# A change to a kernel

A Trainium2 kernel in Tile. Each change is traced through the code before it is run; then its result is given, and at the end why.

## The inputs

From the reference program:

~~~python
D_MODEL = 1024
BATCH = 1
SEQ = 512
DEPTH = 2
N_MIXERS = 2
N_RET = (DEPTH + 1) // 2
N_LRU = DEPTH // 2
RET_HEADS = D_MODEL // 256
RET_DK = 256
RET_DV = 2 * RET_DK
RET_QK_W = RET_HEADS * RET_DK
RET_V_W = RET_HEADS * RET_DV
RET_CHUNK = 128
ROPE_BASE = 10000.0
LRU_WIDTH = 1536
LRU_BLOCK = 256
LRU_BLOCKS = LRU_WIDTH // LRU_BLOCK
LRU_CONV = 4
LRU_C = 8.0
D_FF = ((8 * D_MODEL // 3 + 255) // 256) * 256
NORM_EPS = 1e-6
kernel_name = "hybrid_retention_rglru_sandwich"
_drawn_inputs = setup_inputs
def setup_inputs(seed: int = 0) -> dict:
    key = jax.random.key(seed)
    ks = jax.random.split(key, 16)
    f32 = jnp.float32
    def normal(k, shape, fan_in):
        return jax.random.normal(k, shape, f32) * (fan_in ** -0.5)
    x = jax.random.normal(ks[0], (BATCH, SEQ, D_MODEL), f32)
    ret_w_in = normal(ks[1], (N_RET, D_MODEL, 2 * RET_QK_W + 2 * RET_V_W), D_MODEL)
    ret_w_out = normal(ks[2], (N_RET, RET_V_W, D_MODEL), RET_V_W)
    lru_w_in = normal(ks[3], (N_LRU, D_MODEL, 2 * LRU_WIDTH), D_MODEL)
    lru_conv_w = normal(ks[4], (N_LRU, LRU_CONV, LRU_WIDTH), LRU_CONV)
    lru_conv_b = 0.01 * jax.random.normal(ks[5], (N_LRU, LRU_WIDTH), f32)
    lru_gate_w = normal(ks[6], (N_LRU, 2, LRU_BLOCKS, LRU_BLOCK, LRU_BLOCK), LRU_BLOCK)
    lru_gate_b = 0.01 * jax.random.normal(ks[7], (N_LRU, 2, LRU_BLOCKS, LRU_BLOCK), f32)
    a0 = jax.random.uniform(ks[8], (N_LRU, LRU_WIDTH), f32, minval=0.9, maxval=0.999)
    lru_a_param = jnp.log(a0) - jnp.log1p(-a0)
    lru_w_out = normal(ks[9], (N_LRU, LRU_WIDTH, D_MODEL), LRU_WIDTH)
    norm_g = 1.0 + 0.02 * jax.random.normal(ks[10], (DEPTH, 4, D_MODEL), f32)
    ffn_w_in = normal(ks[11], (DEPTH, D_MODEL, 2 * D_FF), D_MODEL)
    ffn_w_out = normal(ks[12], (DEPTH, D_FF, D_MODEL), D_FF)
    return {"x": x, "ret_w_in": ret_w_in, "ret_w_out": ret_w_out,
            "lru_w_in": lru_w_in, "lru_conv_w": lru_conv_w, "lru_conv_b": lru_conv_b,
            "lru_gate_w": lru_gate_w, "lru_gate_b": lru_gate_b, "lru_a_param": lru_a_param,
            "lru_w_out": lru_w_out, "norm_g": norm_g,
            "ffn_w_in": ffn_w_in, "ffn_w_out": ffn_w_out}
def setup_inputs(seed=0):
    import zlib
    import numpy as np
    out = dict(_drawn_inputs(seed))
    spreads = {}
    factors = {'lru_gate_b': 22.854}
    for name, (base, spread) in spreads.items():
        noise = np.random.default_rng([zlib.crc32(name.encode()), seed]).standard_normal(out[name].shape)
        drawn = base * np.exp(spread * noise) if base else spread * noise
        out[name] = __import__('jax').numpy.asarray(drawn.astype(out[name].dtype))
    for name, factor in factors.items():
        out[name] = (out[name] * factor).astype(out[name].dtype)
    return out
~~~

## The kernel

This version passes the check below.

~~~python
import heapq
from contextlib import ExitStack
import numpy as np
import concourse.bass as bass
import concourse.tile as tile
from concourse import mybir
from concourse._compat import with_exitstack
F32 = mybir.dt.float32
F32R = mybir.dt.float32r
I32 = mybir.dt.int32
AF = mybir.ActivationFunctionType
ALU = mybir.AluOpType
P = 128
S = 512
D = 1024
KD = D // P
HEADS = 4
RW = 1536
NT = RW // P
NB = 6
DFF = 2816
KF = DFF // P
EPS = 1e-6
GAMMA_L0 = -5.0
HALVES = ((0, S // 2), (S // 2, S))
FIRST = 3
LRU_ORDER = [(s[:-1], int(s[-1])) for s in "y0 y1 y2 u0 u1 lg0 u2 lg1 u3 lg2 u4 lg3 y3 u5 lg4 y4 y5 lg5".split()]
BIG = 60
WRAW = 3
WBUF = 8
AHEAD = 3
ACC = 6
NS_PER_COL = 0.4224
W_SUM = 2500
W_SUM2 = 3000
W_R = 2600
class Later:
    def __init__(self):
        self.now, self.queue, self.n = 0.0, [], 0
    def after(self, ns, fn):
        heapq.heappush(self.queue, (self.now + ns, self.n, fn))
        self.n += 1
    def seq(self, *steps):
        steps[0]()
        if len(steps) > 1:
            self.after(steps[1], lambda: self.seq(*steps[2:]))
    def pop(self):
        due, _, fn = heapq.heappop(self.queue)
        self.now = max(self.now, due)
        fn()
    def step(self, ns):
        end = self.now + ns
        while self.queue and self.queue[0][0] <= end:
            self.pop()
        self.now = end
    def until(self, cond):
        while not cond():
            self.pop()
@with_exitstack
def trunk(ctx: ExitStack, tc: tile.TileContext, t: dict):
    nc = tc.nc
    act, dve, pool, pe = nc.scalar, nc.vector, nc.gpsimd, nc.tensor
    cp = ctx.enter_context(tc.tile_pool(name="cp", bufs=1))
    bp = ctx.enter_context(tc.tile_pool(name="bp", bufs=BIG))
    wp = ctx.enter_context(tc.tile_pool(name="wp", bufs=WBUF))
    sp = ctx.enter_context(tc.tile_pool(name="sp", bufs=2))
    pp = ctx.enter_context(tc.tile_pool(name="pp", bufs=ACC, space=bass.MemoryType.PSUM))
    later = Later()
    def big(name, dt=F32):
        return bp.tile([P, S], dt, tag="big", name=name)
    def acc(name):
        return pp.tile([P, S], F32, tag="acc", name=name)
    def aux(name):
        return pp.tile([P, S], F32, tag="aux", name=name, bufs=8 - ACC)
    order, where = [], {}
    def plan(name, w, K, uses=1):
        for c in range(0, K, 4):
            n = min(4, K - c)
            where[name, c] = len(order)
            order.append([f"{name}_{c}", w[:, c:c + n].rearrange("p k m -> p (k m)"), 256 * n, uses])
    def plan_flat(name, parts):
        for c, src in enumerate(parts):
            where[name, c] = len(order)
            order.append([f"{name}_{c}", src, 1024, 1])
    raws, parts = {}, {}
    st = {"raw": 0, "split": 0, "held": 0}
    def load():
        j = st["raw"]
        nm, src, cols, _ = order[j]
        raws[j] = wp.tile([P, 1024], F32, tag="raw", name=f"wr_{nm}", bufs=WRAW)
        nc.sync.dma_start(raws[j][:, :cols], src)
        st["raw"] += 1
    def load_ahead():
        while st["raw"] < min(st["split"] + WRAW, len(order)):
            load()
    def split_next():
        j = st["split"]
        nm, _, cols, _ = order[j]
        if st["raw"] == j:
            load()
        raw = raws.pop(j)
        hi = wp.tile([P, 1024], F32R, tag="whi", name=f"wh_{nm}")
        lo = wp.tile([P, 1024], F32R, tag="wlo", name=f"wl_{nm}")
        act.copy(hi[:, :cols], raw[:, :cols])
        dve.tensor_tensor(lo[:, :cols], raw[:, :cols], hi[:, :cols].bitcast(F32), op=ALU.subtract)
        parts[j] = hi, lo
        st["split"] += 1
        st["held"] += 1
    def advance(i):
        while st["split"] <= min(i + AHEAD, len(order) - 1) and st["held"] < WBUF:
            split_next()
            load_ahead()
    class Chunk:
        def __init__(self, name, c):
            self.i = where[name, c]
        def __enter__(self):
            advance(self.i)
            return parts[self.i]
        def __exit__(self, *_):
            order[self.i][3] -= 1
            if not order[self.i][3]:
                parts.pop(self.i)
                st["held"] -= 1
            later.after(W_SPLIT, lambda: advance(self.i))
    def mm3(out, l, r, first, last):
        (lh, ll), (rh, rl) = l, r
        pe.matmul(out, lhsT=lh, rhs=rh, start=first, stop=False)
        pe.matmul(out, lhsT=lh, rhs=rl, start=False, stop=False)
        pe.matmul(out, lhsT=ll, rhs=rh, start=False, stop=last)
        later.step(3 * out.shape[-1] * NS_PER_COL)
    def products(ps, name, K, X, a, b):
        for c in range(0, K, 4):
            with Chunk(name, c) as (hi, lo):
                for m in range(2):
                    for k in range(c, min(c + 4, K)):
                        later.until(lambda: X[k] is not None)
                        o = (k - c) * 256 + m * P
                        mm3(ps[m][:, a:b], (hi[:, o:o + P], lo[:, o:o + P]),
                            (X[k][0][:, a:b], X[k][1][:, a:b]), k == 0, k == K - 1)
    def group(name, X):
        ps = [acc(f"ps_{name}_{m}") for m in range(2)]
        products(ps, name, KD, X, 0, S)
        return ps
    def joint(names, pss, K, X, a, b):
        for c in range(0, K, 4):
            with ExitStack() as es:
                ws = [es.enter_context(Chunk(n, c)) for n in names]
                for k in range(c, min(c + 4, K)):
                    later.until(lambda: X[k] is not None)
                    for ps, (hi, lo) in zip(pss, ws):
                        for m in range(2):
                            o = (k - c) * 256 + m * P
                            mm3(ps[m][:, a:b], (hi[:, o:o + P], lo[:, o:o + P]),
                                (X[k][0][:, a:b], X[k][1][:, a:b]), k == 0, k == K - 1)
    def first_groups(names, pre):
        pss = [[acc(f"ps_{n}_{m}") for m in range(2)] for n in names]
        a, b = HALVES[0]
        later.until(lambda: pre.halves[0][0] is not None)
        joint(names, pss, KD, pre.halves[0], a, b)
        pre.scale(a, b, 2500)
        a, b = HALVES[1]
        for g, (ps, n) in enumerate(zip(pss, names)):
            products(ps, n, KD, pre.halves[1], a, b)
            if g == 0:
                pre.scale(a, b, 1500)
        return pss
    def split(src, name, put, ns=1200):
        hi, lo = big(f"{name}h", F32R), big(f"{name}l", F32R)
        act.copy(hi, src)
        def low():
            dve.tensor_tensor(lo, src, hi.bitcast(F32), op=ALU.subtract)
            put((hi, lo))
        later.after(ns, low)
    ident = cp.tile([P, P], F32, name="ident")
    ones_sq = cp.tile([P, P], F32, name="ones_sq")
    ng = cp.tile([P, 8, KD], F32, name="ng")
    warm = cp.tile([P, 1], F32, name="warm")
    def rchain(ssq, a, b, n, name, then, wait=2500):
        nt = (b - a) // P
        dgs = []
        def sums():
            ps = aux(f"st_{name}_{a}")
            for i in range(nt):
                pe.matmul(ps[:, i:i + 1], lhsT=ssq[:, a + i * P:a + (i + 1) * P], rhs=ones_sq[:, 0:1], start=True, stop=True)
            m = sp.tile([P, 4], F32, tag="m", name=f"m_{name}_{a}")[:, :nt]
            y = sp.tile([P, 4], F32, tag="y", name=f"y_{name}_{a}", bufs=4)[:, :nt]
            ti = sp.tile([P, 4], I32, tag="ti", name=f"ti_{name}_{a}")[:, :nt]
            tm = sp.tile([P, 4], F32, tag="tm", name=f"tm_{name}_{a}")[:, :nt]
            dve.tensor_scalar(out=m, in0=ps[:, :nt], scalar1=1.0 / n, scalar2=EPS, op0=ALU.mult, op1=ALU.add)
            dve.tensor_scalar(out=ti, in0=m.bitcast(I32), scalar1=1, scalar2=None, op0=ALU.logical_shift_right)
            dve.tensor_scalar(out=y.bitcast(I32), in0=ti, scalar1=-1, scalar2=0x5F3759DF, op0=ALU.mult, op1=ALU.add)
            dve.tensor_scalar(out=m, in0=m, scalar1=-0.5, scalar2=None, op0=ALU.mult)
            for _ in range(3):
                dve.tensor_tensor(tm, y, y, op=ALU.mult)
                dve.tensor_tensor(tm, tm, m, op=ALU.mult)
                dve.scalar_tensor_tensor(out=y, in0=tm, scalar=1.5, in1=y, op0=ALU.add, op1=ALU.mult)
            for i in range(nt):
                dg = sp.tile([P, P], F32, tag="dg", name=f"dg_{name}_{a}_{i}", bufs=4)
                dve.tensor_scalar(out=dg, in0=ident, scalar1=y[:, i:i + 1], scalar2=None, op0=ALU.mult)
                dgs.append(dg)
            later.after(W_R, lambda: spread(y))
        def spread(y):
            pr = aux(f"rb_{name}_{a}")
            for i in range(nt):
                pe.matmul(pr[:, i * P:(i + 1) * P], lhsT=ones_sq, rhs=dgs[i], start=True, stop=True)
            then(pr, y)
        later.after(wait, sums)
    class Pre:
        def __init__(self, gi, name):
            self.gi, self.name = gi, name
            self.tiles = [None] * KD
            self.halves = [[None] * KD, [None] * KD]
            self.there = self.scaled = 0
            self.cols = {}
            self.rb = self.ssq = None
        def high(self, j, x, a, b):
            if self.tiles[j] is None:
                self.tiles[j] = big(f"X{self.name}_{j}h", F32R), big(f"X{self.name}_{j}l", F32R)
            act.activation(self.tiles[j][0][:, a:b], x[:, a:b], AF.Copy, scale=ng[:, self.gi, j:j + 1])
        def low(self, j, x, a, b):
            hi, lo = self.tiles[j]
            dve.scalar_tensor_tensor(out=lo[:, a:b], in0=x[:, a:b], scalar=ng[:, self.gi, j:j + 1],
                                     in1=hi[:, a:b].bitcast(F32), op0=ALU.mult, op1=ALU.subtract)
            for i in range(2):
                if a <= HALVES[i][0] < b:
                    self.halves[i][j] = hi, lo
        def square(self, j, x, a, b, eng):
            if self.ssq is None:
                self.ssq = big(f"pssq_{self.name}")
            if j == 0:
                act.square(self.ssq[:, a:b], x[:, a:b])
                return
            sq = big(f"psq_{self.name}_{j}_{a}")
            act.square(sq[:, a:b], x[:, a:b])
            eng.tensor_tensor(self.ssq[:, a:b], self.ssq[:, a:b], sq[:, a:b], op=ALU.add)
        def scale(self, a, b, wait):
            def then(pr, y):
                if self.rb is None:
                    self.rb = big(f"rb_{self.name}")
                act.copy(self.rb[:, a:b], pr[:, :b - a])
                for i in range((b - a) // P):
                    self.cols[a // P + i] = y[:, i:i + 1]
                self.scaled += 1
            rchain(self.ssq, a, b, D, f"pre{self.name}", then, wait)
    def out_proj(name, K, H, gi, x_src, pre, out, joined=1):
        yg = [big(f"y{name}_{j}") for j in range(KD)]
        ssq = big(f"ssq_{name}")
        xs = [None] * KD
        def tile_done(j, ps, a, b):
            act.activation(yg[j][:, a:b], ps[:, a:b], AF.Copy, scale=ng[:, gi, j:j + 1])
            if j == 0:
                act.square(ssq[:, a:b], ps[:, a:b])
            else:
                sq = big(f"sq_{name}_{j}_{a}")
                act.square(sq[:, a:b], ps[:, a:b])
                later.after(0, lambda: dve.tensor_tensor(ssq[:, a:b], ssq[:, a:b], sq[:, a:b], op=ALU.add))
        def finish(a, b):
            def then(pr, _):
                def add(j):
                    if j < KD:
                        dve.tensor_tensor(yg[j][:, a:b], yg[j][:, a:b], pr[:, :b - a], op=ALU.mult)
                    if 0 < j <= KD:
                        y = yg[j - 1]
                        dve.tensor_tensor(y[:, a:b], y[:, a:b], xs[j - 1][:, a:b], op=ALU.add)
                        nc.sync.dma_start(out[(j - 1) * P:j * P, a:b], y[:, a:b])
                        if pre is not None:
                            pre.high(j - 1, y, a, b)
                            pre.square(j - 1, y, a, b, pool)
                    if j > 1 and pre is not None:
                        pre.low(j - 2, yg[j - 2], a, b)
                    if j <= KD:
                        later.after(STEP if pre is not None else 0, lambda: add(j + 1))
                    elif pre is not None:
                        pre.there += 1
                add(0)
            rchain(ssq, a, b, D, f"post{name}", then, W_SUM if not a else W_SUM2)
        names = [f"{name}{g}" for g in range(4)]
        pss = [[acc(f"ps_{n}_{m}") for m in range(2)] for n in names[:joined]]
        joint(names[:joined], pss, K, H, 0, S)
        for g in range(3):
            if g >= joined:
                pss.append([acc(f"ps_{names[g]}_{m}") for m in range(2)])
                products(pss[g], names[g], K, H, 0, S)
            for m in range(2):
                tile_done(2 * g + m, pss[g][m], 0, S)
        for j in range(KD):
            xs[j] = big(f"xr{name}_{j}")
            pool.dma_start(xs[j], x_src[j * P:(j + 1) * P])
        for a, b in HALVES:
            ps = [acc(f"ps_{names[3]}_{m}_{a}") for m in range(2)]
            products(ps, names[3], K, H, a, b)
            for m in range(2):
                tile_done(6 + m, ps[m], a, b)
            finish(a, b)
    for h in range(HEADS):
        plan(f"q{h}", t["w_q"][h], KD)
        plan(f"k{h}", t["w_k"][h], KD)
        plan_flat(f"v{h}", [t["w_v"][h][:, 2 * c:2 * c + 2].rearrange("p k m -> p (k m)") for c in range(4)])
        for g in range(2):
            plan(f"g{h}_{g}", t["w_g"][2 * h + g], KD)
    def plan_joint(names, ws, K, uses):
        for c in range(0, K, 4):
            n = min(4, K - c)
            for name, w in zip(names, ws):
                where[name, c] = len(order)
                order.append([f"{name}_{c}", w[:, c:c + n].rearrange("p k m -> p (k m)"), 256 * n, uses])
    def plan_out(name, w, K, joined=1):
        plan_joint([f"{name}{g}" for g in range(joined)], [w[g] for g in range(joined)], K, 1)
        for g in range(joined, 4):
            plan(f"{name}{g}", w[g], K, 2 if g == 3 else 1)
    def plan_ffn(layer):
        gs = range(FIRST)
        plan_joint([f"fi{layer}_{g}" for g in gs], [t["w_fi"][layer * KF + g] for g in gs], KD, 2)
        for g in range(FIRST, KF):
            plan(f"fi{layer}_{g}", t["w_fi"][layer * KF + g], KD)
        plan_out(f"fo{layer}_", t["w_fo"][4 * layer:4 * layer + 4], KF)
    plan_out("ro", t["w_ro"], 16)
    plan_ffn(0)
    plan_joint([f"y{g}" for g in range(FIRST)], [t["w_li"][g] for g in range(FIRST)], KD, 2)
    for kind, g in LRU_ORDER[FIRST:]:
        if kind == "lg":
            plan_flat(f"lg{g}", [t["w_lg"][g]])
        else:
            plan(f"{kind}{g}", t["w_li"][g + (NB if kind == "u" else 0)], KD)
    plan_out("lo", t["w_lo"], NT, 2)
    plan_ffn(1)
    pool.memset(warm, 0.0)
    act.activation(warm, warm, AF.Silu)
    pool.memset(ones_sq, 1.0)
    act.dma_start(ng, t["norm_g"])
    pre0 = Pre(0, "r")
    x0 = [big(f"x_{j}") for j in range(KD)]
    for j in range(KD):
        act.dma_start(x0[j], t["x"][j * P:(j + 1) * P])
        if j in (0, 2, 5):
            load()
    pool.dma_start(ident, t["ident"])
    cosr, sinr = big("cosr"), big("sinr")
    cos_raw, sin_raw = big("cos_raw"), big("sin_raw")
    pool.dma_start(cos_raw, t["cos"])
    pool.dma_start(sin_raw, t["sin"])
    for j in range(KD):
        pre0.high(j, x0[j], 0, S)
        if j in (0, 3):
            advance(-AHEAD + (0 if j == 0 else 1))
        pre0.low(j, x0[j], 0, S)
    for j in range(KD):
        pre0.square(j, x0[j], 0, S, dve)
    pre0.there = 2
    X = pre0.halves[0]
    pre0.scale(0, S, 8000)
    def rope(ps, name, put):
        a, b, c, d = (big(f"{name}_{z}") for z in "abcd")
        dve.tensor_tensor(a, ps[0], cosr, op=ALU.mult)
        dve.tensor_tensor(c, ps[0], sinr, op=ALU.mult)
        dve.tensor_tensor(b, ps[1], sinr, op=ALU.mult)
        dve.tensor_tensor(d, ps[1], cosr, op=ALU.mult)
        dve.tensor_tensor(a, a, b, op=ALU.subtract)
        dve.tensor_tensor(c, c, d, op=ALU.add)
        def parts_():
            split(a, f"{name}1", lambda z: put(0, z))
            split(c, f"{name}2", lambda z: put(1, z))
        later.after(3500, parts_)
    Hr = [None] * 16
    for h in range(HEADS):
        dec = sp.tile([P, 640], F32, tag="dec", name=f"dec_{h}", bufs=1)
        pool.dma_start(dec, t["decay"][h])
        q, k = [None, None], [None, None]
        psq = group(f"q{h}", X)
        if not h:
            later.until(lambda: pre0.scaled)
            dve.tensor_tensor(cosr, cos_raw, pre0.rb, op=ALU.mult)
            dve.tensor_tensor(sinr, sin_raw, pre0.rb, op=ALU.mult)
        rb = pre0.rb
        rope(psq, f"q{h}", q.__setitem__)
        rope(group(f"k{h}", X), f"k{h}", k.__setitem__)
        pv = [acc(f"pv{h}_{i}") for i in range(4)]
        for c in range(4):
            with Chunk(f"v{h}", c) as (hi, lo):
                for i in range(4):
                    for kk in range(2):
                        kt = 2 * c + kk
                        mm3(pv[i], (X[kt][0][:, i * P:(i + 1) * P], X[kt][1][:, i * P:(i + 1) * P]),
                            (hi[:, kk * 512:(kk + 1) * 512], lo[:, kk * 512:(kk + 1) * 512]), kt == 0, kt == KD - 1)
        V = [None] * 4
        def center(pv, V, h):
            vs = [big(f"vs{h}_{i}") for i in range(4)]
            sm = sp.tile([P, 4], F32, tag="sm", name=f"sm{h}")
            nm = sp.tile([P, 4], F32, tag="nm", name=f"nm{h}")
            vh = []
            def mean():
                dve.tensor_scalar(out=nm, in0=sm, scalar1=-1.0 / 512, scalar2=None, op0=ALU.mult)
                for i in range(4):
                    vh.append(big(f"v{h}_{i}h", F32R))
                    act.activation(vh[i], vs[i], AF.Identity, bias=nm[:, i:i + 1])
            def low():
                for i in range(4):
                    vl = big(f"v{h}_{i}l", F32R)
                    dve.scalar_tensor_tensor(out=vl, in0=vs[i], scalar=nm[:, i:i + 1], in1=vh[i].bitcast(F32), op0=ALU.add, op1=ALU.subtract)
                    V[i] = vh[i], vl
            for i in range(4):
                act.activation(vs[i], pv[i], AF.Copy, scale=pre0.cols[i], accum_out=sm[:, i:i + 1])
            later.seq(lambda: None, 2800, mean, 1500, low)
        center(pv, V, h)
        later.until(lambda: None not in q + k)
        Sc = [None] * 4
        sh = [big(f"s{h}_{i}h", F32R) for i in range(3)]
        sl = [big(f"s{h}_{i}l", F32R) for i in range(3)]
        for i in range(4):
            q0 = min(i * P, 256)
            n = S - q0
            ps = acc(f"psc{h}_{i}")
            for d in range(2):
                mm3(ps[:, :n], (k[d][0][:, i * P:(i + 1) * P], k[d][1][:, i * P:(i + 1) * P]),
                    (q[d][0][:, q0:], q[d][1][:, q0:]), d == 0, d == 1)
            def weigh(i=i, q0=q0, n=n, ps=ps, Sc=Sc, dec=dec):
                sf = big(f"sf{h}_{i}")
                d0 = P + q0 - i * P
                dve.tensor_tensor(sf[:, :n], ps[:, :n], dec[:, d0:d0 + n], op=ALU.mult)
                o = 256 if i == 3 else 0
                hi, lo = sh[min(i, 2)][:, o:o + n], sl[min(i, 2)][:, o:o + n]
                def low():
                    dve.tensor_tensor(lo, sf[:, :n], hi.bitcast(F32), op=ALU.subtract)
                    Sc[i] = hi, lo, q0, n
                later.seq(lambda: None, 800, lambda: act.copy(hi, sf[:, :n]), 900, low)
            weigh()
        sg = []
        for g in range(2):
            for m, ps in enumerate(group(f"g{h}_{g}", X)):
                gr = big(f"sg{h}_{2 * g + m}")
                dve.tensor_tensor(gr, ps, rb, op=ALU.mult)
                sg.append(gr)
                later.after(700 * (m + 1), lambda gr=gr: act.activation(gr, gr, AF.Silu))
            if h == HEADS - 1:
                for i in range(6 * g, 6 * g + 6):
                    split(Hr[i], f"Hr{i}", lambda z, i=i: Hr.__setitem__(i, z))
        later.until(lambda: None not in V + Sc)
        og = [big(f"og{h}_{e}") for e in range(4)]
        ssq = big(f"ossq{h}")
        for e in range(4):
            ps = acc(f"pav{h}_{e}")
            for i in range(4):
                hi, lo, q0, n = Sc[i]
                mm3(ps[:, q0:], (V[i][0][:, e * P:(e + 1) * P], V[i][1][:, e * P:(e + 1) * P]), (hi, lo), i == 0, i == 3)
            if e == 0:
                act.square(ssq, ps)
            else:
                sq = big(f"osq{h}_{e}")
                act.square(sq, ps)
            dve.tensor_tensor(og[e], ps, sg[e], op=ALU.mult)
            if e:
                dve.tensor_tensor(ssq, ssq, sq, op=ALU.add)
        def then(pr, _, og=og, h=h):
            for e in range(4):
                i = 4 * h + e
                dve.tensor_tensor(og[e], og[e], pr, op=ALU.mult)
                if h < HEADS - 1:
                    Hr[i] = og[e]
                else:
                    split(og[e], f"Hr{i}", lambda z, i=i: Hr.__setitem__(i, z))
        rchain(ssq, 0, S, 512, f"gn{h}", then)
    spill = [t["x1"], t["x2"], t["x3"]]
    pre1 = Pre(2, "f0")
    out_proj("ro", 16, Hr, 1, t["x"], pre1, spill[0])
    def ffn(layer, pre, x_src, nxt, out, mid=None):
        X = pre.halves[0]
        H = [None] * KF
        def done(g, ps):
            gr, ur = big(f"gr{layer}_{g}"), big(f"ur{layer}_{g}")
            dve.tensor_tensor(gr, ps[0], pre.rb, op=ALU.mult)
            dve.tensor_tensor(ur, ps[1], pre.rb, op=ALU.mult)
            later.seq(lambda: None,
                      700, lambda: act.activation(gr, gr, AF.Silu),
                      1000, lambda: dve.tensor_tensor(gr, gr, ur, op=ALU.mult),
                      700, lambda: split(gr, f"Hf{layer}_{g}", lambda z: H.__setitem__(g, z)))
        pss = first_groups([f"fi{layer}_{g}" for g in range(FIRST)], pre)
        later.until(lambda: pre.scaled > 1)
        for g in range(FIRST):
            done(g, pss[g])
        for g in range(FIRST, KF):
            done(g, group(f"fi{layer}_{g}", X))
            if g == 8 and mid:
                mid()
        out_proj(f"fo{layer}_", KF, H, 4 * layer + 3, x_src, nxt, out)
    lv = cp.tile([P, 8, NT], F32, name="lv")
    n8 = cp.tile([P, NT], F32, name="n8")
    p4 = cp.tile([P, NT], F32, name="p4")
    def decay_rates():
        ab = cp.tile([P, NT], F32, name="ab")
        e = cp.tile([P, NT], F32, name="e")
        s = cp.tile([P, NT], F32, name="s")
        s2 = cp.tile([P, NT], F32, name="s2")
        ap_ = lv[:, 7]
        pool.dma_start(lv, t["lru_v"])
        def first():
            act.activation(ab, ap_, AF.Abs)
            act.activation(e, ab, AF.Exp, scale=-1.0)
        def second():
            dve.tensor_scalar(out=s, in0=e, scalar1=2.0, scalar2=None, op0=ALU.add)
            dve.reciprocal(s, s)
            dve.tensor_tensor(s, s, e, op=ALU.mult)
            dve.tensor_tensor(s2, s, s, op=ALU.mult)
            dve.tensor_scalar(out=e, in0=s2, scalar1=2.0 / 17, scalar2=2.0 / 15, op0=ALU.mult, op1=ALU.add)
            for n in (13, 11, 9, 7, 5, 3, 1):
                dve.tensor_tensor(e, e, s2, op=ALU.mult)
                dve.tensor_scalar(out=e, in0=e, scalar1=2.0 / n, scalar2=None, op0=ALU.add)
            dve.tensor_tensor(e, e, s, op=ALU.mult)
            dve.tensor_scalar(out=ab, in0=ap_, scalar1=-1.0, scalar2=0.0, op0=ALU.mult, op1=ALU.max)
            dve.tensor_tensor(e, e, ab, op=ALU.add)
            dve.tensor_scalar(out=n8, in0=e, scalar1=-8.0, scalar2=None, op0=ALU.mult)
            dve.tensor_scalar(out=p4, in0=e, scalar1=4.0, scalar2=None, op0=ALU.mult)
        later.seq(lambda: None, 5000, first, 4000, second)
    pre2 = Pre(4, "l")
    ffn(0, pre1, spill[0], pre2, spill[1], decay_rates)
    X = pre2.halves[0]
    H, GY, U, HS = [None] * NT, {}, {}, {}
    def y_branch(blk, ps):
        y = [big(f"yb{2 * blk + m}") for m in range(2)]
        for m in range(2):
            dve.tensor_tensor(y[m], ps[m], pre2.rb, op=ALU.mult)
        def gelu():
            for m in range(2):
                act.activation(y[m], y[m], AF.Gelu_apprx_tanh)
                GY[2 * blk + m] = y[m]
            if 2 * blk in HS:
                merge(blk)
        later.after(1400, gelu)
    def u_branch(blk, ps):
        ups, us = [], []
        for m in range(2):
            up = sp.tile([P, S + 3], F32, tag="up", name=f"up{2 * blk + m}")
            pool.memset(up[:, 0:3], 0.0)
            dve.tensor_tensor(up[:, 3:], ps[m], pre2.rb, op=ALU.mult)
            ups.append(up)
            us.append(big(f"u{2 * blk + m}"))
        def bias():
            for m in range(2):
                ct = 2 * blk + m
                act.activation(us[m], ups[m][:, 3:], AF.Identity, bias=lv[:, 4, ct:ct + 1], scale=lv[:, 3, ct:ct + 1])
        def conv():
            for m in range(2):
                ct = 2 * blk + m
                for w in range(3):
                    dve.scalar_tensor_tensor(out=us[m], in0=ups[m][:, w:w + S], scalar=lv[:, w, ct:ct + 1], in1=us[m], op0=ALU.mult, op1=ALU.add)
        def parts_():
            for m in range(2):
                ct = 2 * blk + m
                split(us[m], f"us{ct}", lambda z, ct=ct, u=us[m]: U.__setitem__(ct, (u, z)))
        later.seq(lambda: None, 1000, bias, 800, conv, 3500, parts_)
    def merge(blk):
        for ct in (2 * blk, 2 * blk + 1):
            y = GY[ct]
            dve.tensor_tensor(y, y, HS[ct], op=ALU.mult)
            later.after(800, lambda y=y, ct=ct: split(y, f"Hl{ct}", lambda z: H.__setitem__(ct, z)))
    def recurrence(blk):
        gates = {}
        cts = (2 * blk, 2 * blk + 1)
        later.until(lambda: all(ct in U for ct in cts))
        with Chunk(f"lg{blk}", 0) as (hi, lo):
            for gt in range(2):
                for m in range(2):
                    ps = acc(f"pg{blk}_{gt}_{m}")
                    for kk in range(2):
                        o = (kk * 2 + gt) * 256 + m * P
                        mm3(ps, (hi[:, o:o + P], lo[:, o:o + P]), U[cts[kk]][1], kk == 0, kk == 1)
                    gates[gt, m] = ps
        ps_, gates = gates, {}
        for gt in range(2):
            for m in range(2):
                gg = gates[gt, m] = big(f"gate{blk}_{gt}_{m}")
                act.activation(gg, ps_[gt, m], AF.Sigmoid, bias=lv[:, 5 + gt, cts[m]:cts[m] + 1])
        ws = [big(f"w{ct}") for ct in cts]
        for m in range(2):
            act.activation(ws[m], gates[0, m], AF.Tanh, scale=p4[:, cts[m]:cts[m] + 1])
        def exps():
            for m in range(2):
                act.activation(gates[0, m], gates[0, m], AF.Exp, scale=n8[:, cts[m]:cts[m] + 1])
            for m in range(2):
                act.activation(ws[m], ws[m], AF.Sqrt)
        def inputs():
            for m in range(2):
                dve.tensor_tensor(gates[1, m], gates[1, m], U[cts[m]][0], op=ALU.mult)
        def scan():
            for m in range(2):
                a, i, w, u = gates[0, m], gates[1, m], ws[m], U[cts[m]][0]
                dve.scalar_tensor_tensor(out=w, in0=a, scalar=1.0, in1=w, op0=ALU.add, op1=ALU.mult)
                dve.tensor_tensor(i, i, w, op=ALU.mult)
                dve.tensor_tensor_scan(u, a, i, 0.0, op0=ALU.mult, op1=ALU.add)
                HS[cts[m]] = u
            if cts[0] in GY:
                merge(blk)
        later.seq(lambda: None, 2000, inputs, 100, exps, 7500, scan)
    for kind, blk in LRU_ORDER[FIRST:]:
        if kind == "u" and blk == 0:
            pss = first_groups([f"y{g}" for g in range(FIRST)], pre2)
            later.until(lambda: pre2.scaled > 1)
            for g in range(FIRST):
                y_branch(g, pss[g])
        if kind == "y":
            y_branch(blk, group(f"y{blk}", X))
        elif kind == "u":
            u_branch(blk, group(f"u{blk}", X))
        else:
            recurrence(blk)
    pre3 = Pre(6, "f1")
    out_proj("lo", NT, H, 5, spill[1], pre3, spill[2], 2)
    ffn(1, pre3, spill[2], None, t["out"])
    later.until(lambda: not later.queue)
STEP = 1050
W_SPLIT = 1800
W_P = 2500
def _tiles(w, groups):
    K, M = w.shape
    return np.ascontiguousarray(w.reshape(K // P, P, groups, M // groups).transpose(2, 1, 0, 3))
def _cols(v):
    v = np.asarray(v)
    return np.ascontiguousarray(np.moveaxis(v.reshape(*v.shape[:-1], -1, P), -1, 0))
def kernel(x, ret_w_in, ret_w_out, lru_w_in, lru_conv_w, lru_conv_b, lru_gate_w, lru_gate_b, lru_a_param, lru_w_out, norm_g, ffn_w_in, ffn_w_out):
    import concourse.bacc as bacc
    from concourse.bass_utils import run_bass_kernel_spmd
    f = np.float32
    inv = f(1.0) / (f(10000.0) ** (np.arange(P, dtype=f) / f(P)))
    ang = np.arange(S, dtype=f)[None, :] * inv[:, None]
    lg = np.log1p(-np.exp2(f(GAMMA_L0) - np.arange(HEADS, dtype=f))).astype(np.float64)
    rel = np.arange(640)[None, :] - P - np.arange(P)[:, None]
    decay = np.where(rel >= 0, np.exp(np.maximum(rel, 0)[None] * lg[:, None, None]) / 16.0, 0.0).astype(f)
    wi = np.asarray(ret_w_in)[0]
    fi = np.asarray(ffn_w_in).reshape(2, KD, P, 2, KF, P).transpose(0, 4, 2, 1, 3, 5)
    fo = np.asarray(ffn_w_out)
    lgw = np.asarray(lru_gate_w)[0].reshape(2, NB, 2, P, 256).transpose(1, 3, 2, 0, 4)
    arrays = {
        "x": np.asarray(x)[0].T,
        "w_q": _tiles(wi[:, :1024], 4),
        "w_k": _tiles(wi[:, 1024:2048], 4),
        "w_v": _tiles(wi[:, 2048:4096], 4),
        "w_g": _tiles(wi[:, 4096:], 8),
        "w_ro": _tiles(np.asarray(ret_w_out)[0], 4),
        "w_fi": fi.reshape(2 * KF, P, KD, 256),
        "w_fo": np.concatenate([_tiles(fo[0], 4), _tiles(fo[1], 4)]),
        "w_li": _tiles(np.asarray(lru_w_in)[0], 12),
        "w_lg": lgw.reshape(NB, P, 1024),
        "w_lo": _tiles(np.asarray(lru_w_out)[0], 4),
        "norm_g": _cols(np.asarray(norm_g).reshape(8, D)),
        "lru_v": np.concatenate([_cols(np.asarray(lru_conv_w)[0]), _cols(lru_conv_b), _cols(np.asarray(lru_gate_b)[0].reshape(2, RW)), _cols(lru_a_param)], axis=1),
        "cos": np.cos(ang),
        "sin": np.sin(ang),
        "decay": decay,
        "ident": np.eye(P, dtype=f),
    }
    nc = bacc.Bacc("TRN2", target_bir_lowering=False, num_devices=1)
    ins, t = {}, {}
    for name, a in arrays.items():
        a = np.ascontiguousarray(a)
        ins[f"in_{name}"] = a
        t[name] = nc.dram_tensor(f"in_{name}", a.shape, F32, kind="ExternalInput").ap()
    t["out"] = nc.dram_tensor("out_x", (D, S), F32, kind="ExternalOutput").ap()
    with tile.TileContext(nc) as tc:
        with tc.tile_pool(name="dp", bufs=1, space=bass.MemoryType.DRAM) as dp:
            for i in range(1, 4):
                t[f"x{i}"] = dp.tile([D, S], F32, name=f"x{i}")
            with tc.manual_schedule():
                trunk(tc, t)
    r = run_bass_kernel_spmd(nc, [ins], core_ids=[0])
    return np.ascontiguousarray(r.results[0]["out_x"].T)[None]
~~~

## The check

Each version is built for the chip and then run in the instruction-level simulator with its race detector on. The run must end, and the outputs must be finite and agree with the reference within bounds. A version can fail by a data race, a semaphore race, a deadlock, NaN or inf, wrong values, a read of memory that it has not written, or a refusal by the build. The simulator fills memory that was never written with NaN and refuses most reads of bytes that still belong to an earlier tile. Tile gives a tile its slot at its first write; tiles of one tag take their slots in the order in which the code first writes them, while other ready work may be reordered; a deadlock over slots is found when the kernel is built.

## Change 1, to the kernel above

~~~diff
--- before.py
+++ after.py
@@ -24,7 +24,7 @@
 GAMMA_L0 = -5.0
 HALVES = ((0, S // 2), (S // 2, S))
 FIRST = 3
-LRU_ORDER = [(s[:-1], int(s[-1])) for s in "y0 y1 y2 u0 u1 lg0 u2 lg1 u3 lg2 u4 lg3 y3 u5 lg4 y4 y5 lg5".split()]
+LRU_ORDER = [(s[:-1], int(s[-1])) for s in "u0 y0 u1 y1 lg0 u2 y2 lg1 u3 y3 lg2 u4 y4 lg3 u5 lg4 y5 lg5".split()]
 BIG = 60
 WRAW = 3
 WBUF = 8
@@ -106,6 +106,18 @@
         parts[j] = hi, lo
         st["split"] += 1
         st["held"] += 1
+    def load_parts(j):
+        raws[j] = wp.tile([P, 1024], F32, tag="raw", name=f"wr_{order[j][0]}", bufs=WRAW)
+        parts[j] = (wp.tile([P, 1024], F32R, tag="whi", name=f"wh_{order[j][0]}"),
+                    wp.tile([P, 1024], F32R, tag="wlo", name=f"wl_{order[j][0]}"))
+        for z in ("raw", "split", "held"):
+            st[z] += 1
+    def load_part(j, k):
+        nc.sync.dma_start(raws[j][:, k * 256:(k + 1) * 256], order[j][1][:, k * 256:(k + 1) * 256])
+    def split_part(j, k):
+        raw, hi, lo = (z[:, k * 256:(k + 1) * 256] for z in (raws[j], *parts[j]))
+        act.copy(hi, raw)
+        dve.tensor_tensor(lo, raw, hi.bitcast(F32), op=ALU.subtract)
     def advance(i):
         while st["split"] <= min(i + AHEAD, len(order) - 1) and st["held"] < WBUF:
             split_next()
@@ -316,7 +328,7 @@
         plan_out(f"fo{layer}_", t["w_fo"][4 * layer:4 * layer + 4], KF)
     plan_out("ro", t["w_ro"], 16)
     plan_ffn(0)
-    plan_joint([f"y{g}" for g in range(FIRST)], [t["w_li"][g] for g in range(FIRST)], KD, 2)
+    plan_joint([f"{kind}{g}" for kind, g in LRU_ORDER[:FIRST]], [t["w_li"][g + (NB if kind == "u" else 0)] for kind, g in LRU_ORDER[:FIRST]], KD, 2)
     for kind, g in LRU_ORDER[FIRST:]:
         if kind == "lg":
             plan_flat(f"lg{g}", [t["w_lg"][g]])
@@ -325,25 +337,28 @@
     plan_out("lo", t["w_lo"], NT, 2)
     plan_ffn(1)
     pool.memset(warm, 0.0)
-    act.activation(warm, warm, AF.Silu)
     pool.memset(ones_sq, 1.0)
-    act.dma_start(ng, t["norm_g"])
     pre0 = Pre(0, "r")
+    cosr, sinr = big("cosr"), big("sinr")
+    dec0 = sp.tile([P, 640], F32, tag="dec", name="dec_0", bufs=1)
+    nc.sync.dma_start(ng, t["norm_g"])
     x0 = [big(f"x_{j}") for j in range(KD)]
     for j in range(KD):
-        act.dma_start(x0[j], t["x"][j * P:(j + 1) * P])
-        if j in (0, 2, 5):
-            load()
-    pool.dma_start(ident, t["ident"])
-    cosr, sinr = big("cosr"), big("sinr")
-    cos_raw, sin_raw = big("cos_raw"), big("sin_raw")
-    pool.dma_start(cos_raw, t["cos"])
-    pool.dma_start(sin_raw, t["sin"])
+        nc.sync.dma_start(x0[j], t["x"][j * P:(j + 1) * P])
+        if j % 4 == 0:
+            load_parts(j // 4)
+        load_part(j // 4, j % 4)
+    act.activation(warm, warm, AF.Silu)
     for j in range(KD):
         pre0.high(j, x0[j], 0, S)
-        if j in (0, 3):
-            advance(-AHEAD + (0 if j == 0 else 1))
+        split_part(j // 4, j % 4)
         pre0.low(j, x0[j], 0, S)
+    load_ahead()
+    cos_raw, sin_raw = big("cos_raw"), big("sin_raw")
+    nc.sync.dma_start(cos_raw, t["cos"])
+    nc.sync.dma_start(sin_raw, t["sin"])
+    nc.sync.dma_start(ident, t["ident"])
+    nc.sync.dma_start(dec0, t["decay"][0])
     for j in range(KD):
         pre0.square(j, x0[j], 0, S, dve)
     pre0.there = 2
@@ -363,8 +378,11 @@
         later.after(3500, parts_)
     Hr = [None] * 16
     for h in range(HEADS):
-        dec = sp.tile([P, 640], F32, tag="dec", name=f"dec_{h}", bufs=1)
-        pool.dma_start(dec, t["decay"][h])
+        if h:
+            dec = sp.tile([P, 640], F32, tag="dec", name=f"dec_{h}", bufs=1)
+            pool.dma_start(dec, t["decay"][h])
+        else:
+            dec = dec0
         q, k = [None, None], [None, None]
         psq = group(f"q{h}", X)
         if not h:
@@ -538,9 +556,9 @@
                 ct = 2 * blk + m
                 act.activation(us[m], ups[m][:, 3:], AF.Identity, bias=lv[:, 4, ct:ct + 1], scale=lv[:, 3, ct:ct + 1])
         def conv():
-            for m in range(2):
-                ct = 2 * blk + m
-                for w in range(3):
+            for w in range(3):
+                for m in range(2):
+                    ct = 2 * blk + m
                     dve.scalar_tensor_tensor(out=us[m], in0=ups[m][:, w:w + S], scalar=lv[:, w, ct:ct + 1], in1=us[m], op0=ALU.mult, op1=ALU.add)
         def parts_():
             for m in range(2):
@@ -582,26 +600,26 @@
                 dve.tensor_tensor(gates[1, m], gates[1, m], U[cts[m]][0], op=ALU.mult)
         def scan():
             for m in range(2):
-                a, i, w, u = gates[0, m], gates[1, m], ws[m], U[cts[m]][0]
-                dve.scalar_tensor_tensor(out=w, in0=a, scalar=1.0, in1=w, op0=ALU.add, op1=ALU.mult)
-                dve.tensor_tensor(i, i, w, op=ALU.mult)
-                dve.tensor_tensor_scan(u, a, i, 0.0, op0=ALU.mult, op1=ALU.add)
-                HS[cts[m]] = u
+                dve.scalar_tensor_tensor(out=ws[m], in0=gates[0, m], scalar=1.0, in1=ws[m], op0=ALU.add, op1=ALU.mult)
+            for m in range(2):
+                dve.tensor_tensor(gates[1, m], gates[1, m], ws[m], op=ALU.mult)
+            for m in range(2):
+                u = HS[cts[m]] = U[cts[m]][0]
+                dve.tensor_tensor_scan(u, gates[0, m], gates[1, m], 0.0, op0=ALU.mult, op1=ALU.add)
             if cts[0] in GY:
                 merge(blk)
         later.seq(lambda: None, 2000, inputs, 100, exps, 7500, scan)
+    def branch(kind, blk, ps):
+        (y_branch if kind == "y" else u_branch)(blk, ps)
+    pss = first_groups([f"{kind}{blk}" for kind, blk in LRU_ORDER[:FIRST]], pre2)
+    later.until(lambda: pre2.scaled > 1)
+    for n, ((kind, blk), ps) in enumerate(zip(LRU_ORDER, pss)):
+        later.after(2000 * n, lambda kind=kind, blk=blk, ps=ps: branch(kind, blk, ps))
     for kind, blk in LRU_ORDER[FIRST:]:
-        if kind == "u" and blk == 0:
-            pss = first_groups([f"y{g}" for g in range(FIRST)], pre2)
-            later.until(lambda: pre2.scaled > 1)
-            for g in range(FIRST):
-                y_branch(g, pss[g])
-        if kind == "y":
-            y_branch(blk, group(f"y{blk}", X))
-        elif kind == "u":
-            u_branch(blk, group(f"u{blk}", X))
+        if kind == "lg":
+            recurrence(blk)
         else:
-            recurrence(blk)
+            branch(kind, blk, group(f"{kind}{blk}", X))
     pre3 = Pre(6, "f1")
     out_proj("lo", NT, H, 5, spill[1], pre3, spill[2], 2)
     ffn(1, pre3, spill[2], None, t["out"])
~~~

### Trace

1. Hunks in order.
 - `LRU_ORDER` is permuted: u0 y0 u1 first, then `y1 lg0 u2 y2 lg1 u3 y3 lg2 u4 y4 lg3 u5 lg4 y5 lg5`.
 - New `load_parts`, `load_part`, `split_part` touch tags raw, whi, wlo and the `st` counters.
 - `plan_joint` takes u and y names.
 - Startup: most DMAs move to `nc.sync`; `dec0`, `cosr`, `sinr` are named earlier; chunks 0 and 1 load in quarters.
 - `dec` for h = 0 becomes `dec0` (tag dec, 1 slot).
 - `conv` and `scan` swap loop nesting.
 - The first three branches go through `later.after(2000 * n, ...)`, touching the acc tag (6 PSUM slots).

2. Does the new order match the plan? All of u0..u5, y0..y5 and lg0..lg5 occur once, 18 items. The joint plan uses `w_li[g + NB]` for u and `w_li[g]` for y, as the plain plan does. Names u0, y0, u1 go into `where` at c = 0 and 4 with uses 2. `first_groups` enters each chunk once in `joint` and once in `products`, so `held` returns to its earlier value. The remaining plan iterates the same `LRU_ORDER[FIRST:]` as the consumer.

3. Quartered loading. j = 0 calls `load_parts(0)`, giving raw = split = held = 1; j = 4 calls `load_parts(1)`, giving 2. Chunks 0 and 1 are q0_0 and q0_4, both 1024 columns. Quarter k covers `k*256:(k+1)*256`: 0..256 for j = 0, 512..768 for j = 6, 768..1024 for j = 7. All eight quarters are loaded, then split by the same indices, so both hi and lo are full before `Chunk("q0", 0)` returns `parts[0]`. The copy and subtract keep the full version's operands and dtypes; only the column range shrinks.

4. Can the raw slots jam the sync queue? `load_ahead` sees raw = 2 and a bound of 2 + 3 = 5, so it loads 2, 3, 4. Raw 2 takes the third slot; raw 3 needs raw 0 back and raw 4 needs raw 1. Their readers, `act.copy` and the subtract in `split_part`, are issued earlier and depend only on x, ng and raw DMAs that stand earlier on sync. The cos, sin, ident and dec0 DMAs behind them are not needed by those readers. No cycle forms. Entries 0 and 1 staying in `raws` is only a Python reference: `advance(0)` pops 2 next.

5. Startup reads. `ng` and `x0` are DMA-written before `pre0.high`. `ident` is DMA-written before the `dg` scaling inside `rchain`, which comes through `later.after(8000)`. `cos_raw` and `sin_raw` are written before the products into `cosr`. `warm` is memset before its Silu. Naming `cosr` early takes no slot, since its first write is still the product with `pre0.rb`. The DMAs are plain, without cast, so the sync queue may carry them: the Trainium skill's DMA page puts simple loads on HWDGE and cast or accumulate on GpSimd.

6. `dec0`: one slot, written by DMA. Head 0's `weigh` multiplies read it immediately, in code before head 1's `pool.dma_start(dec, ...)`, so its release does not depend on that next write.

7. `conv` reorder: for each m the taps still run w = 0, 1, 2 after `bias`, so the sums are identical. `scan`: `ws` uses gate 0, gate 1 uses `ws`, then the scan writes u; the m = 0 and m = 1 tiles are distinct. `HS` is set for both before `merge`. The multiply by the old u in `inputs` precedes it.

8. Deferred branches. After `first_groups` all six acc slots hold u0, y0, u1. Nothing has yet been issued that reads them for evacuation. `group("y1")` runs its first three matmuls before any `later.step`: does that write wait for a reader standing behind it? The write needs the slot of ps_u0_0, whose reader is the DVE multiply in `u_branch(0)`. That multiply is issued at the first step, 3*512*0.4224 = 649 ns, being due at +0. It sits on DVE, needs only finished u0 matmuls, `pre2.rb` and the up tile, and nothing from y1. Work on another engine may go ahead if neither it nor anything ahead of it there needs the waiting matmul, so DVE releases the slot while PE waits.

9. Could something ahead of it on DVE need y1? Splits made on entering y1's chunk are bounded by `held < WBUF`, so their slots come from chunks whose matmuls are already issued. No chunk of y1 has exited. So no cycle is found there. How `tc.manual_schedule()` treats a release traced after its waiter is not printed; that leaves a residual build risk.

10. The rest of y1: m = 1 starts after four mm3, about 2600 ns, when u0's readers and the y0 branch (+2000) are issued. The u1 branch comes at +4000. The group lasts 16 × 649 ≈ 10.4 µs, so all three are issued before `recurrence(0)` takes four more acc slots (those of y0 and u1).

11. Tag up, 2 slots: u0 runs branch at 0, bias at 1000, conv at 1800; u1's memset comes at 4000, after the last u0 reader. Later u groups are further apart.

12. Is `merge` run exactly once per block? Whichever of gelu and scan finishes second sees the other's entry. Each y precedes its lg; for y5 the gelu fires 1400 ns on, during lg5, well before that block's scan. `U[0]` and `U[1]` arrive near 6500 ns, and `later.until` guards them anyway. Lambdas bind kind, blk and ps by default.

13. Big slots late: around y5, X 16, rb 1, H of blocks 0-3 16, block 4 about 10, block 5's u parts 6, near 49 of 60. Then X is released as y5 ends. No shortage is visible.

14. Weighing: no wrong index, missing write or unordered access was found. The riskiest new access is y1's first matmul into a slot whose reader is issued behind it; the `later.after(2000 * n, ...)` entry for n = 0, due at the first step on another engine, closes it. The forecast is a pass, with a slot deadlock at build as the main alternative.

Verdict before the run: it passes the check (chance of passing: 77 in 100).

### Result

The version passed the check.

## Why change 1 passed

A near version deadlocked:

~~~text
DeadlockException: Deadlock detected!
Tile up2_6874 (needed by I-6875, InstMemset from kernel.py::550) is waiting for a slot of tag 'up' of pool 'sp' (bufs=2); all of that tag's slots are held by up0_6866, up1_6870.
Tile wr_y2_4_6892 (needed by I-6893, InstDMACopy from kernel.py::91) is waiting for a slot of tag 'raw' of pool 'wp' (bufs=3); all of that tag's slots are held by wr_u2_0_6531, wr_u2_4_6537, wr_y2_0_6840.
If the tiles on a line above must be live at the same time, raise bufs= for their tag or give some of them another tag.
  line 675, in kernel: with tile.TileContext(nc) as tc:
~~~

From that version to this one:

~~~diff
--- before.py
+++ after.py
@@ -25,5 +25,5 @@
 HALVES = ((0, S // 2), (S // 2, S))
 FIRST = 3
-LRU_ORDER = [(s[:-1], int(s[-1])) for s in "u0 u1 y0 y1 lg0 u2 y2 lg1 u3 y3 lg2 u4 y4 lg3 u5 lg4 y5 lg5".split()]
+LRU_ORDER = [(s[:-1], int(s[-1])) for s in "u0 y0 u1 y1 lg0 u2 y2 lg1 u3 y3 lg2 u4 y4 lg3 u5 lg4 y5 lg5".split()]
 BIG = 60
 WRAW = 3
@@ -614,6 +614,6 @@
     pss = first_groups([f"{kind}{blk}" for kind, blk in LRU_ORDER[:FIRST]], pre2)
     later.until(lambda: pre2.scaled > 1)
-    for (kind, blk), ps in zip(LRU_ORDER, pss):
-        branch(kind, blk, ps)
+    for n, ((kind, blk), ps) in enumerate(zip(LRU_ORDER, pss)):
+        later.after(2000 * n, lambda kind=kind, blk=blk, ps=ps: branch(kind, blk, ps))
     for kind, blk in LRU_ORDER[FIRST:]:
         if kind == "lg":
~~~

It could most easily have broken on tag `up`, which has two slots, one block's pair. `u_branch(1)` first writes `up2`. That slot comes free only when block 0's `bias` and three `conv` taps have read `up0`, and those are traced 1000 and 1800 ns after `u_branch(0)`.

The near version called `branch(kind, blk, ps)` in a bare loop with u1 straight after u0. The memset of `up2` (tile 6874) was therefore traced right after `up0_6866` and `up1_6870`, before those readers. Block 1's multiply into `up[:, 3:]` likely stood on DVE ahead of block 0's `conv`, closing the cycle. The message names the waiting slot but not that pair. The `raw` line is likely downstream: the stalled engines no longer free raw tiles by splitting.

`later.after(2000 * n, ...)` prevents this, and with u1 third in `LRU_ORDER` its branch is due at 4000, after `conv` at 1800. The new order without the delay would still trace u1 at once (not run); u1 second with the delay would fall at 2000, 200 ns after `conv` (not run).

In the kernel before the change, u1's own group of about 10.4 µs separated the two branches. Tracing a slot's readers before the next first write that needs it is the safe order for `up`, by code and message; it is not needed everywhere, since the `acc` write of step 8 is traced ahead of its reader and builds.

On a chip. No chip run of this version is shown, and a pass in the simulator leaves that open.

The trace in hindsight. The forecast was right. Step 11 decided it: two `up` slots, u0's `conv` at 1800, u1's memset at 4000; the near version's message confirms that this tag is the one that breaks. Step 14 nevertheless ranks the `acc` slot first.

Recounted: 3 × 512 × 0.4224 = 649 ns per `mm3`, 16 of them 10.4 µs, `U` arriving at 1800 + 3500 + 1200 = 6500 ns, and 18 items in `LRU_ORDER`.

Step 9's doubt about `tc.manual_schedule()` rested on unprinted behaviour; the pass settles that the `acc` write traced ahead of its reader builds. Step 13's 49 of 60 is an estimate; the pass shows only that the slots suffice.

To carry over. When a change brings two calls that share a small tag closer together, set the trace time of the earlier call's last deferred reader against the first write of the later call that needs its slot, counting the slots one call uses.
